# A change to a kernel

A Trainium2 kernel in Tile. Each change is traced through the code before it is run; then its result is given, and at the end why.

## The inputs

From the reference program:

~~~python
D_MODEL = 1024
BATCH = 1
SEQ = 512
DEPTH = 1
DEC_BATCH = 8
DEC_SEQ = 8
PAST_LEN = 2048
PAGE_SIZE = 128
BRANCH_W = D_MODEL // 2
N_BRANCH = 3
RET_HEADS = 4
RET_DV = BRANCH_W // RET_HEADS
RET_DK = RET_DV // 2
RET_W = RET_HEADS * RET_DV
RET_CHUNK = 128
ATT_HEADS = 8
ATT_KV_HEADS = 2
ATT_DH = BRANCH_W // ATT_HEADS
WINDOW = 128
CONV_DIM = BRANCH_W
CONV_W = 3
D_FF = 4 * D_MODEL
D_PLE = 256
EPS = 1e-6
IN_SPLITS = (RET_HEADS * RET_DK, RET_HEADS * RET_DK, RET_W, RET_W,
             ATT_HEADS * ATT_DH, ATT_KV_HEADS * ATT_DH, ATT_KV_HEADS * ATT_DH,
             CONV_DIM, CONV_DIM, CONV_DIM, N_BRANCH * D_MODEL)
N_IN = sum(IN_SPLITS)
kernel_name = 'hybrid_retention_swa_shortconv_decoder_step'
_drawn_inputs = setup_inputs
def setup_inputs(seed: int = 0) -> dict:
    key = jax.random.key(seed)
    ks = jax.random.split(key, 24)
    f32 = jnp.float32
    win = min(WINDOW, PAST_LEN)
    def nrm(k, shape, scale):
        return jax.random.normal(k, shape, f32) * scale
    def gain(k):
        return 1.0 + 0.05 * jax.random.normal(k, (DEPTH, D_MODEL), f32)
    return {
        'x_prompt': nrm(ks[0], (BATCH, SEQ, D_MODEL), 1.0),
        'x_sample': nrm(ks[1], (DEC_BATCH, DEC_SEQ, D_MODEL), 1.0),
        'p_prompt': nrm(ks[2], (DEPTH, BATCH, SEQ, D_PLE), 1.0),
        'p_sample': nrm(ks[3], (DEPTH, DEC_BATCH, DEC_SEQ, D_PLE), 1.0),
        'state_ret': nrm(ks[4], (DEPTH, DEC_BATCH, RET_HEADS, RET_DK, RET_DV), 1.0),
        'cache_win_k': nrm(ks[5], (DEPTH, DEC_BATCH, win, ATT_KV_HEADS, ATT_DH), 1.0),
        'cache_win_v': nrm(ks[6], (DEPTH, DEC_BATCH, win, ATT_KV_HEADS, ATT_DH), 1.0),
        'state_conv': nrm(ks[7], (DEPTH, DEC_BATCH, CONV_W - 1, CONV_DIM), 1.0),
        'g_mix_pre': gain(ks[8]),
        'w_in': nrm(ks[9], (DEPTH, D_MODEL, N_IN), D_MODEL ** -0.5),
        'conv_w': nrm(ks[10], (DEPTH, CONV_W, CONV_DIM), CONV_W ** -0.5),
        'attn_sinks': nrm(ks[11], (DEPTH, ATT_HEADS), 0.5),
        'w_branch': nrm(ks[12], (DEPTH, N_BRANCH, BRANCH_W, D_MODEL), BRANCH_W ** -0.5),
        'w_out': nrm(ks[13], (DEPTH, D_MODEL, D_MODEL), D_MODEL ** -0.5),
        'g_mix_post': gain(ks[14]),
        'g_ffn_pre': gain(ks[15]),
        'w_ff1': nrm(ks[16], (DEPTH, D_MODEL, D_FF), D_MODEL ** -0.5),
        'w_ff2': nrm(ks[17], (DEPTH, D_FF, D_MODEL), D_FF ** -0.5),
        'g_ffn_post': gain(ks[18]),
        'g_ple': gain(ks[19]),
        'w_ple_gate': nrm(ks[20], (DEPTH, D_MODEL, D_MODEL), D_MODEL ** -0.5),
        'w_ple_proj': nrm(ks[21], (DEPTH, D_PLE, D_MODEL), D_PLE ** -0.5),
    }
def setup_inputs(seed=0):
    import zlib
    import numpy as np
    out = dict(_drawn_inputs(seed))
    spreads = {}
    factors = {'attn_sinks': 4.232, 'g_ple': 23.482}
    for name, (base, spread) in spreads.items():
        noise = np.random.default_rng([zlib.crc32(name.encode()), seed]).standard_normal(out[name].shape)
        drawn = base * np.exp(spread * noise) if base else spread * noise
        out[name] = __import__('jax').numpy.asarray(drawn.astype(out[name].dtype))
    for name, factor in factors.items():
        out[name] = (out[name] * factor).astype(out[name].dtype)
    return out
~~~

## The kernel

This version passes the check below.

~~~python
from contextlib import ExitStack
import concourse.bass as bass
import concourse.tile as tile
from concourse import bass_utils, mybir
from concourse._compat import with_exitstack
F32 = mybir.dt.float32
F32R = mybir.dt.float32r
AF = mybir.ActivationFunctionType
ALU = mybir.AluOpType
AX = mybir.AxisListType
P = 128
T = 576
H = 288
NP = 512
EPS = 1e-6
SLOPES = [2.0 ** (-(h + 1)) for h in range(8)]
C_IDENT, C_DMASK, C_QDEC, C_KDEC, C_CDEC, C_DMS, C_QDS, C_KDS, C_DIST, C_ATTS, C_END = (
    0, 128, 640, 1152, 1156, 1158, 1414, 1446, 1478, 1734, 2118)
S_G, S_CW, S_SC, S_SINK, S_SINKS, S_END = 0, 40, 52, 116, 124, 125
def panels():
    out = []
    def cols(name, ms):
        for m in ms:
            out.append([(name, k, m) for k in range(8)])
    cols("rq", range(2))
    cols("rk", range(2))
    cols("rv", range(4))
    cols("rg", range(4))
    for t in range(4):
        cols("cc", [t])
        cols("ch", [t])
        cols("cb", [t])
    for n in ("conv", "ret", "att"):
        if n == "ret":
            cols("ak", [0])
            cols("av", [0])
            cols("aq", range(4))
        for mp in range(4):
            cols("g" + n, [2 * mp])
            out.append([("b" + n, k, m) for m in (2 * mp, 2 * mp + 1) for k in range(4)])
            cols("g" + n, [2 * mp + 1])
    cols("wo", range(8))
    out.append([("pp", k, m) for m in range(4) for k in range(2)])
    for c in range(4):
        cols("f1", range(8 * c, 8 * c + 8))
        out.extend([[("f2", 8 * c + k, m) for k in range(8)] for m in range(8)])
    out.append([("pp", k, m) for m in range(4, 8) for k in range(2)])
    cols("pg", range(8))
    return out
@with_exitstack
def decoder_step(ctx: ExitStack, tc: tile.TileContext, xT, pT, W, consts, smalls, s0q, s0t, ckT, cv,
                 yT, o_rp, o_rs, o_akT, o_avT, o_ck, o_cv, o_conv):
    nc = tc.nc
    V, A, G, PE = nc.vector, nc.scalar, nc.gpsimd, nc.tensor
    cpool = ctx.enter_context(tc.tile_pool(name="cpool", bufs=1))
    big = ctx.enter_context(tc.tile_pool(name="big", bufs=14))
    wst = ctx.enter_context(tc.tile_pool(name="wst", bufs=2))
    whi = ctx.enter_context(tc.tile_pool(name="whi", bufs=3))
    wlo = ctx.enter_context(tc.tile_pool(name="wlo", bufs=3))
    tmp = ctx.enter_context(tc.tile_pool(name="tmp", bufs=5))
    hlf = ctx.enter_context(tc.tile_pool(name="hlf", bufs=3))
    bgt = ctx.enter_context(tc.tile_pool(name="bgt", bufs=5))
    sml = ctx.enter_context(tc.tile_pool(name="sml", bufs=4))
    psum = ctx.enter_context(tc.tile_pool(name="psum", bufs=8, space=bass.MemoryType.PSUM))
    uid = [0]
    def nm(s):
        uid[0] += 1
        return f"{s}{uid[0]}"
    def bigt(dt=F32, s="big"):
        return big.tile([P, 4, T], dt, tag="big", name=nm(s))
    def tmpt(dt=F32):
        return tmp.tile([P, T], dt, tag="tmp", name=nm("tmp"))
    def bgtile(dt=F32):
        return bgt.tile([P, 512], dt, tag="bgt", name=nm("bgt"))
    def bank(s="ps"):
        return psum.tile([P, 512], F32, tag="ps", name=nm(s))
    def halft():
        return hlf.tile([P, H], F32, tag="hlf", name=nm("hlf"))
    class Act8:
        def __init__(self, dt=F32, s="a8", n=2):
            self.t = [bigt(dt, s) for _ in range(n)]
        def __call__(self, k):
            return self.t[k // 4][:, k % 4, :]
    plan = panels()
    wprep = {}
    def prep(j, pieces=1):
        if j >= len(plan) or j in wprep:
            return
        st = wst.tile([P, 8, P], F32, tag="wst", name=nm("wst"))
        hi = whi.tile([P, 8, P], F32R, tag="whi", name=nm("whi"))
        lo = wlo.tile([P, 8, P], F32R, tag="wlo", name=nm("wlo"))
        wprep[j] = (hi, lo)
        n = 8 // pieces
        for q in range(pieces):
            c = slice(n * q, n * q + n)
            nc.sync.dma_start(out=st[:, c, :].rearrange("p k m -> p (k m)"), in_=W[j][:, n * P * q:n * P * q + n * P])
            A.copy(out=hi[:, c, :], in_=st[:, c, :])
            V.tensor_tensor(out=lo[:, c, :], in0=st[:, c, :], in1=hi[:, c, :].bitcast(F32), op=ALU.subtract)
            yield
    pos = [0]
    def need(j):
        for _ in prep(j):
            pass
    def nextw(ahead=2):
        j = pos[0]
        for q in range(j, j + ahead + 1):
            need(q)
        pos[0] += 1
        return wprep.pop(j)
    bg = []
    def pump(n=1):
        for _ in range(n):
            while bg:
                try:
                    next(bg[0])
                    break
                except StopIteration:
                    bg.pop(0)
    def drain():
        while bg:
            pump()
    HS = (slice(0, H), slice(H, T))
    def mm(w, kw, ps, xh, xl, first, last):
        hi, lo = w
        for lhs, rhs, s, e in ((hi, xh, first, False), (hi, xl, False, False), (lo, xh, False, last)):
            for i, p in enumerate(ps):
                if p is not None:
                    PE.matmul(p[:, :H], lhsT=lhs[:, kw, :], rhs=rhs[:, HS[i]], start=s, stop=e)
    def unit(w, xh, xl, kws, ks, half=None):
        ps = [bank("pm") if half in (None, i) else None for i in range(2)]
        n = len(ks)
        for q in range(n):
            mm(w, kws[q], ps, xh(ks[q]), xl(ks[q]), q == 0, q == n - 1)
            if q % 4 == 3:
                pump()
        return ps
    def kgroup(ws, xh, xl, half=None):
        ps = [[bank("pm") if half in (None, i) else None for i in range(2)] for _ in ws]
        for k in range(8):
            for w, p in zip(ws, ps):
                mm(w, k, p, xh(k), xl(k), k == 0, k == 7)
        return ps
    sm = cpool.tile([P, S_END], F32, name="sm")
    A.dma_start(out=sm, in_=smalls)
    X = Act8(F32, "x")
    cst = cpool.tile([P, C_END], F32, name="cst")
    ident = cst[:, C_IDENT:C_IDENT + P]
    ones_d = cpool.tile([P, P], F32, name="ones_d")
    V.memset(ones_d, 1.0 / 1024.0)
    ones_h = cpool.tile([P, P], F32, name="ones_h")
    V.memset(ones_h, 1.0 / 128.0)
    mhalf = cpool.tile([P, 18], F32, name="mhalf")
    V.memset(mhalf, -0.5)
    def gain(i, k):
        return sm[:, S_G + 8 * i + k:S_G + 8 * i + k + 1]
    def rsqrt(v, w, out, c=1.0):
        nb = w // 32
        t1 = tmpt()
        V.transpose(t1[:, :w], v)
        tv = t1[:, :w].rearrange("p (b q) -> p b q", q=32)
        a = sml.tile([P, 18], F32, tag="rs_a", name=nm("rs_a"))
        b = sml.tile([P, 18], F32, tag="rs_b", name=nm("rs_b"))
        d = sml.tile([P, 18], F32, tag="rs_d", name=nm("rs_d"))
        a, b, d = a[:, :nb], b[:, :nb], d[:, :nb]
        V.tensor_scalar(a, tv[:, :, 0], EPS, None, op0=ALU.add)
        G.tensor_tensor(out=b, in0=a, in1=mhalf[:, :nb], op=ALU.pow)
        V.scalar_tensor_tensor(d, b, -0.5 * c, b, op0=ALU.mult, op1=ALU.mult)
        V.tensor_tensor(out=d, in0=d, in1=a, op=ALU.mult)
        t2 = tmpt()
        t2v = t2[:, :w].rearrange("p (b q) -> p b q", q=32)
        V.scalar_tensor_tensor(t2v, d.unsqueeze(2).to_broadcast([P, nb, 32]), 1.5 * c,
                               b.unsqueeze(2).to_broadcast([P, nb, 32]), op0=ALU.add, op1=ALU.mult)
        V.transpose(out, t2[:, :w])
    def stats(sq_sum, rb, i):
        p = bank("pb")
        PE.matmul(p[:, :H], lhsT=ones_d, rhs=sq_sum[:, HS[i]], start=True, stop=True)
        rsqrt(p[:, :H], H, rb[:, HS[i]])
    def sqsum(src, k, acc):
        if k == 0:
            A.activation(acc, src, AF.Square)
        else:
            s = tmpt()
            A.activation(s, src, AF.Square)
            V.tensor_tensor(out=acc, in0=acc, in1=s, op=ALU.add)
    def split_gain(src, gi, k, hi, lo):
        A.activation(hi, src, AF.Copy, scale=gain(gi, k))
        V.scalar_tensor_tensor(lo, src, gain(gi, k), hi.bitcast(F32), op0=ALU.mult, op1=ALU.subtract)
    def split(src, hi, lo):
        A.copy(out=hi, in_=src)
        V.tensor_tensor(out=lo, in0=src, in1=hi.bitcast(F32), op=ALU.subtract)
    def times_r(out, ps, r):
        for i in range(2):
            V.tensor_tensor(out=out[:, HS[i]], in0=ps[i][:, :H], in1=r[:, HS[i]], op=ALU.mult)
    XH, XL = Act8(F32R, "xh"), Act8(F32R, "xl")
    ss = cpool.tile([P, T], F32, tag="ss", name="ss1")
    rb = cpool.tile([P, T], F32, tag="rb", name="rb1")
    for k in range(8):
        A.dma_start(out=X(k), in_=xT[:, k, :])
    first = [prep(0, 4), prep(1, 4)]
    for k in range(8):
        if k % 2 == 0:
            for f in first:
                next(f)
        split_gain(X(k), 0, k, XH(k), XL(k))
    nc.sync.dma_start(out=cst, in_=consts)
    ps_first = kgroup([wprep.pop(0), wprep.pop(1)], XH, XL)
    pos[0] = 2
    for k in range(8):
        sqsum(X(k), k, ss)
    ident_k = list(range(8))
    ps_first.append(unit(nextw(), XH, XL, ident_k, ident_k))
    for i in range(2):
        stats(ss, rb, i)
    def z_unit():
        if ps_first:
            return ps_first.pop(0)
        return unit(nextw(), XH, XL, ident_k, ident_k)
    rq = bigt(F32, "rq")
    rk = bigt(F32, "rk")
    rv = bigt(F32, "rv")
    rg = bigt(F32, "rg")
    G.memset(rq, 0.0)
    for t in range(2):
        ps = z_unit()
        for hh in range(2):
            r = slice(64 * hh, 64 * hh + 64)
            for i in range(2):
                V.tensor_tensor(out=rq[r, 2 * t + hh, HS[i]], in0=ps[i][r, :H], in1=rb[r, HS[i]], op=ALU.mult)
    for t in range(2):
        times_r(rk[:, t, :], z_unit(), rb)
    for t in range(4):
        times_r(rv[:, t, :], z_unit(), rb)
    for t in range(4):
        z = tmpt()
        times_r(z, z_unit(), rb)
        th = tmpt()
        A.activation(th, z, AF.Tanh, scale=0.5)
        V.scalar_tensor_tensor(rg[:, t, :], th, 1.0, z, op0=ALU.add, op1=ALU.mult)
    RH, RL = bigt(F32R, "rh"), bigt(F32R, "rl")
    def ret_out(po, w, c0):
        ov = po[:, :4 * w]
        sq = bgtile()
        A.activation(sq[:, :4 * w], ov, AF.Square)
        yield
        pn = bank("pb")
        PE.matmul(pn[:, :4 * w], lhsT=ones_h, rhs=sq[:, :4 * w], start=True, stop=True)
        rs = bgtile()
        rsqrt(pn[:, :4 * w], 4 * w, rs[:, :4 * w], 0.5)
        t1 = bgtile()
        t1v = t1[:, :4 * w].rearrange("p (h i) -> p h i", h=4)
        V.tensor_tensor(out=t1v, in0=ov.rearrange("p (h i) -> p h i", h=4), in1=rg[:, :, c0:c0 + w], op=ALU.mult)
        V.tensor_tensor(out=t1[:, :4 * w], in0=t1[:, :4 * w], in1=rs[:, :4 * w], op=ALU.mult)
        split(t1v, RH[:, :, c0:c0 + w], RL[:, :, c0:c0 + w])
    def hrow(h):
        return slice(64 * (h % 2), 64 * (h % 2) + 64)
    def ret_gen():
        vt = big.tile([P, 4, T], F32, tag="big", name="vt")
        state = None
        for c in range(4):
            cs = slice(128 * c, 128 * c + 128)
            pv = bank("pb")
            for h in range(4):
                PE.transpose(pv[:, 128 * h:128 * h + 128], rv[:, h, cs], ident)
            vc = vt[:, c, :512]
            A.copy(out=vc, in_=pv)
            pst = bank("pb")
            for h in range(4):
                PE.matmul(pst[:, 128 * h:128 * h + 128], lhsT=rk[:, h // 2, cs], rhs=rq[:, h, cs],
                          start=True, stop=True)
            st = bgtile()
            V.tensor_tensor(out=st, in0=pst, in1=cst[:, C_DMASK:C_DMASK + 512], op=ALU.mult)
            pk = bank("pb")
            for hp in range(2):
                PE.transpose(pk[:, 128 * hp:128 * hp + 128], rk[:, hp, cs], ident)
            kd = bgtile()
            V.tensor_tensor(out=kd[:, :256].rearrange("p (h d) -> p h d", h=4),
                            in0=pk[:, :256].rearrange("p (h d) -> p h d", h=4),
                            in1=cst[:, C_KDEC:C_KDEC + 4].unsqueeze(2).to_broadcast([P, 4, 64]), op=ALU.mult)
            if c:
                qd = bgtile().rearrange("p (h i) -> p h i", h=4)
                V.tensor_tensor(out=qd, in0=rq[:, :, cs],
                                in1=cst[:, C_QDEC:C_QDEC + 512].rearrange("p (h i) -> p h i", h=4), op=ALU.mult)
            yield
            po = bank("pb")
            for h in range(4):
                o = po[:, 128 * h:128 * h + 128]
                PE.matmul(o, lhsT=vc[:, 128 * h:128 * h + 128], rhs=st[:, 128 * h:128 * h + 128], start=True, stop=c == 0)
                if c:
                    PE.matmul(o, lhsT=state[:, h // 2, :], rhs=qd[:, h, :], start=False, stop=True)
            yield
            pu = bank("pb")
            for h in range(4):
                PE.matmul(pu[hrow(h), 128 * (h // 2):128 * (h // 2) + 128], lhsT=kd[:, 64 * h:64 * h + 64],
                          rhs=vc[:, 128 * h:128 * h + 128], start=True, stop=True)
            new = sml.tile([P, 2, P], F32, tag="rstate", name=nm("rstate"), bufs=2)
            if c == 0:
                A.copy(out=new, in_=pu[:, :256].rearrange("p (h e) -> p h e", h=2))
            else:
                for hp in range(2):
                    V.scalar_tensor_tensor(new[:, hp, :], state[:, hp, :], cst[:, C_CDEC + hp:C_CDEC + hp + 1],
                                           pu[:, 128 * hp:128 * hp + 128], op0=ALU.mult, op1=ALU.add)
            state = new
            yield from ret_out(po, 128, 128 * c)
            yield
        G.dma_start(out=o_rp, in_=state)
        ts = slice(NP, T)
        pv = bank("pb")
        for h in range(4):
            PE.transpose(pv[:64, 128 * h:128 * h + 128], rv[:, h, ts], ident)
        vs = bgtile()
        A.copy(out=vs[:64, :], in_=pv[:64, :])
        pst = bank("pb")
        for h in range(4):
            PE.matmul(pst[:64, 64 * h:64 * h + 64], lhsT=rk[:, h // 2, ts], rhs=rq[:, h, ts],
                      start=True, stop=True)
        st = bgtile()
        V.tensor_tensor(out=st[:64, :256], in0=pst[:64, :256], in1=cst[:64, C_DMS:C_DMS + 256], op=ALU.mult)
        qbd = st[:, 256:].rearrange("p (h b g i) -> p h b g i", h=2, b=8, g=2)
        for h in range(4):
            V.tensor_tensor(out=qbd[:, h // 2, :, h % 2, :], in0=rq[:, h, ts].rearrange("p (b i) -> p b i", b=8),
                            in1=cst[:, C_QDS + 8 * h:C_QDS + 8 * h + 8].unsqueeze(1).to_broadcast([P, 8, 8]),
                            op=ALU.mult)
        yield
        pk = bank("pb")
        for hp in range(2):
            PE.transpose(pk[:64, 128 * hp:128 * hp + 128], rk[:, hp, ts], ident)
        ks = bgtile()
        A.copy(out=ks[:64, :256], in_=pk[:64, :256])
        po = bank("pb")
        for h in range(4):
            PE.matmul(po[:, 64 * h:64 * h + 64], lhsT=vs[:64, 128 * h:128 * h + 128], rhs=st[:64, 64 * h:64 * h + 64],
                      start=h == 0, stop=False, skip_group_check=True)
        yield
        pov = po[:, :256].rearrange("p (h b i) -> p h b i", h=4, b=8)
        for hp in range(2):
            for q in range(2):
                s0 = bgtile()
                nc.sync.dma_start(out=s0, in_=s0q[:, hp, 4 * q:4 * q + 4, :].rearrange("p b e -> p (b e)"))
                for b in range(4):
                    PE.matmul(pov[:, 2 * hp:2 * hp + 2, 4 * q + b, :], lhsT=s0[:, 128 * b:128 * b + 128],
                              rhs=qbd[:, hp, 4 * q + b, :, :], start=False, stop=True, skip_group_check=True)
                yield
        yield from ret_out(po, 64, NP)
        yield
        for h in range(4):
            kx = bgtile()
            V.tensor_tensor(out=kx[:64, :].rearrange("p (b d) -> p b d", b=8),
                            in0=ks[:64, 64 * h:64 * h + 64].unsqueeze(1).to_broadcast([64, 8, 64]),
                            in1=cst[:64, C_KDS + 8 * h:C_KDS + 8 * h + 8].unsqueeze(2).to_broadcast([64, 8, 64]),
                            op=ALU.mult)
            s0 = bgtile()
            nc.sync.dma_start(out=s0, in_=s0t[:, h, :])
            yield
            pu = bank("pb")
            PE.matmul(pu, lhsT=vs[:64, 128 * h:128 * h + 128], rhs=kx[:64, :], start=True, stop=True)
            cd = float((1.0 - 2.0 ** (-5.0 - h)) ** 8)
            V.scalar_tensor_tensor(s0, s0, cd, pu, op0=ALU.mult, op1=ALU.add)
            G.dma_start(out=o_rs[:, h, :], in_=s0)
    bg.append(ret_gen())
    CH, CL = bigt(F32R, "ch"), bigt(F32R, "cl")
    co = cpool.tile([P, 4, 18], F32, name="co")
    def conv_tile(t):
        def tap(j):
            return sm[:, S_CW + 3 * t + j:S_CW + 3 * t + j + 1]
        cc = tmpt()
        times_r(cc, z_unit(), rb)
        u = tmp.tile([P, 594], F32, tag="ubuf", name=nm("ubuf"), bufs=1)
        us = u[:, 514:].rearrange("p (b j) -> p b j", j=10)
        G.memset(u[:, 0:2], 0.0)
        G.tensor_copy(out=us[:, :, 0:2], in_=sm[:, S_SC + 16 * t:S_SC + 16 * t + 16].rearrange("p (b j) -> p b j", j=2))
        z = tmpt()
        times_r(z, z_unit(), rb)
        V.tensor_tensor(out=u[:, 2:514], in0=z[:, :NP], in1=cc[:, :NP], op=ALU.mult)
        V.tensor_tensor(out=us[:, :, 2:10], in0=z[:, NP:].rearrange("p (b j) -> p b j", j=8),
                        in1=cc[:, NP:].rearrange("p (b j) -> p b j", j=8), op=ALU.mult)
        y = tmpt()
        for yv, src in ((y[:, :NP], lambda j: u[:, j:j + NP]),
                        (y[:, NP:].rearrange("p (b j) -> p b j", j=8), lambda j: us[:, :, j:j + 8])):
            A.activation(yv, src(0), AF.Copy, scale=tap(0))
            V.scalar_tensor_tensor(yv, src(1), tap(1), yv, op0=ALU.mult, op1=ALU.add)
            V.scalar_tensor_tensor(yv, src(2), tap(2), yv, op0=ALU.mult, op1=ALU.add)
        G.tensor_copy(out=co[:, t, 0:2], in_=u[:, 512:514])
        G.tensor_copy(out=co[:, t, 2:18].rearrange("p (b j) -> p b j", j=2), in_=us[:, :, 8:10])
        cb = tmpt()
        times_r(cb, z_unit(), rb)
        V.tensor_tensor(out=y, in0=y, in1=cb, op=ALU.mult)
        split(y, CH[:, t, :], CL[:, t, :])
    for t in range(4):
        conv_tile(t)
    G.dma_start(out=o_conv, in_=co)
    def grow(g):
        return slice(64 * g, 64 * g + 64)
    def softmax(sv, nh, sink, rec):
        mx = sml.tile([P, 8], F32, tag="mx", name=nm("mx"))[:, :nh]
        nmx = sml.tile([P, 8], F32, tag="nmx", name=nm("nmx"))[:, :nh]
        den = sml.tile([P, 8], F32, tag="den", name=nm("den"))[:, :nh]
        es = sml.tile([P, 8], F32, tag="es", name=nm("es"))[:, :nh]
        V.tensor_reduce(out=mx, in_=sv, axis=AX.X, op=ALU.max)
        V.tensor_tensor(out=mx, in0=mx, in1=sink, op=ALU.max)
        V.tensor_scalar(nmx, mx, -1.0, None, op0=ALU.mult)
        for h in range(nh):
            A.activation(sv[:, h, :], sv[:, h, :], AF.Exp, bias=nmx[:, h:h + 1], accum_out=den[:, h:h + 1])
        V.tensor_tensor(out=es, in0=sink, in1=nmx, op=ALU.add)
        A.activation(es, es, AF.Exp)
        V.tensor_tensor(out=den, in0=den, in1=es, op=ALU.add)
        V.reciprocal(den, den)
        for h in range(nh):
            V.tensor_scalar(sv[:, h, :], sv[:, h, :], den[:, h:h + 1], None, op0=ALU.mult)
    def att_inputs():
        akv = bigt(F32, "akv")
        ak, av = akv[:, 0, :], akv[:, 1, :]
        avt = akv[:, 2:4, :].rearrange("p a b -> p (a b)")
        aq = bigt(F32, "aq")
        times_r(ak, z_unit(), rb)
        G.dma_start(out=o_akT, in_=ak[:, 384:])
        times_r(av, z_unit(), rb)
        G.dma_start(out=o_avT, in_=av[:, 384:])
        for t in range(4):
            ps = z_unit()
            for i in range(2):
                V.scalar_tensor_tensor(aq[:, t, HS[i]], ps[i][:, :H], 0.125, rb[:, HS[i]], op0=ALU.mult, op1=ALU.mult)
        return ak, av, avt, aq
    def att_gen(ak, av, avt, aq):
        AH, AL = ahl
        for q in range(2):
            pv = bank("pb")
            cs = range(4) if q == 0 else range(4, 5)
            for i, c in enumerate(cs):
                w = 128 if c < 4 else 64
                PE.transpose(pv[:w, 128 * i:128 * i + 128], av[:, 128 * c:128 * c + w], ident)
            if q == 0:
                A.copy(out=avt[:, :512], in_=pv)
            else:
                A.copy(out=avt[:64, 512:640], in_=pv[:64, :128])
        sink = sm[:, S_SINK:S_SINK + 8]
        def scores(n):
            w = 128 if n == 0 else 256
            k0 = max(0, 128 * (n - 1))
            s = bigt(F32, "s").rearrange("p a b -> p (a b)")[:, :8 * w].rearrange("p (h k) -> p h k", h=8)
            dist = cst[:, C_DIST + 256 - w:C_DIST + 256]
            for t in range(0, 4, 2):
                p = [bank("pb") for g in range(2)]
                for i in range(2):
                    for g in range(2):
                        PE.matmul(p[g][:, i * w:i * w + w], lhsT=aq[grow(g), t + i, 128 * n:128 * n + 128],
                                  rhs=ak[grow(g), k0:k0 + w], start=True, stop=True)
                for i in range(2):
                    for g in range(2):
                        h = 4 * g + t + i
                        V.scalar_tensor_tensor(s[:, h, :], dist, -SLOPES[h], p[g][:, i * w:i * w + w],
                                               op0=ALU.mult, op1=ALU.add)
                yield
            softmax(s, 8, sink, None)
            return s
        def values(n, s):
            nk = 1 if n == 0 else 2
            po = bank("pb")
            for kh in range(nk):
                chunk = n - nk + 1 + kh
                for g in range(2):
                    pt = bank("pb")
                    for t in range(4):
                        PE.transpose(pt[:, 128 * t:128 * t + 128], s[:, 4 * g + t, 128 * kh:128 * kh + 128], ident)
                    sb = bgtile()
                    A.copy(out=sb, in_=pt)
                    yield
                    PE.matmul(po[grow(g), :], lhsT=avt[:, 128 * chunk + 64 * g:128 * chunk + 64 * g + 64], rhs=sb,
                              start=kh == 0, stop=kh == nk - 1)
            pv = po.rearrange("p (t q) -> p t q", t=4)
            cs = slice(128 * n, 128 * n + 128)
            split(pv, AH[:, :, cs], AL[:, :, cs])
        ckv = [bigt(F32, "ckv").rearrange("p a b -> p (a b)")[:, :2048] for _ in range(1)][0]
        ck = ckv[:, :1024].rearrange("p (b s) -> p b s", b=8)
        cvv = ckv[:, 1024:].rearrange("p (b s) -> p b s", b=8)
        nc.sync.dma_start(out=ck, in_=ckT)
        nc.sync.dma_start(out=cvv, in_=cv)
        aqs = avt[:, 640:896]
        V.tensor_copy(out=aqs.rearrange("p (b t i) -> p t b i", b=8, t=4),
                      in_=aq[:, :, NP:].rearrange("p t (b i) -> p t b i", b=8))
        yield
        sq = [bgtile()[:, :384].rearrange("p (n k) -> p n k", n=2) for _ in range(2)]
        for q in range(2):
            p = bank("pb")
            for n in (2 * q, 2 * q + 1):
                c0 = 192 * (n % 2)
                for j in range(4):
                    b, g = 2 * n + j // 2, j % 2
                    lhs = aqs[grow(g), 32 * b:32 * b + 32]
                    PE.matmul(p[32 * j:32 * j + 32, c0:c0 + 128], lhsT=lhs, rhs=ck[grow(g), b, :], start=True, stop=True,
                              tile_position=(64 * g, 32 * j))
                for j in range(4):
                    b, g = 2 * n + j // 2, j % 2
                    lhs = aqs[grow(g), 32 * b:32 * b + 32]
                    PE.matmul(p[32 * j:32 * j + 32, c0 + 128:c0 + 192], lhsT=lhs, rhs=ak[grow(g), NP:], start=True,
                              stop=True, tile_position=(64 * g, 32 * j))
            pq = p[:, :384].rearrange("p (n k) -> p n k", n=2)
            V.tensor_tensor(out=sq[q][:, :, :128], in0=pq[:, :, :128],
                            in1=cst[:, C_ATTS:C_ATTS + 128].unsqueeze(1).to_broadcast([P, 2, 128]), op=ALU.add)
            V.tensor_tensor(out=sq[q][:, :, 128:], in0=pq[:, :, 128:],
                            in1=cst[:, C_ATTS + 128 + 128 * q:C_ATTS + 256 + 128 * q].rearrange("p (n k) -> p n k", n=2),
                            op=ALU.add)
            softmax(sq[q], 2, sm[:, S_SINKS:S_SINKS + 1].to_broadcast([P, 2]), None)
            yield
        yield
        pt = bank("pb")
        for n in range(4):
            PE.transpose(pt[:, 128 * n:128 * n + 128], sq[n // 2][:, n % 2, :128], ident)
        sc = bgtile()
        A.copy(out=sc, in_=pt)
        pt = bank("pb")
        for n in range(4):
            PE.transpose(pt[:64, 128 * n:128 * n + 128], sq[n // 2][:, n % 2, 128:], ident)
        sn = bgtile()
        A.copy(out=sn[:64, :], in_=pt[:64, :])
        yield
        po = bank("pb")
        snv = sn.rearrange("p (n b g c) -> p n b g c", n=4, b=2, g=2)
        for g in range(2):
            PE.matmul(po[grow(g), :256].rearrange("p (a c) -> p a c", a=8), lhsT=avt[:64, 512 + 64 * g:576 + 64 * g],
                      rhs=snv[:64, :, :, g, :].rearrange("p n b c -> p (n b) c"),
                      start=True, stop=False, skip_group_check=True)
        for b in range(8):
            for g in range(2):
                c0 = 128 * (b // 2) + 64 * (b % 2) + 32 * g
                PE.matmul(po[grow(g), 32 * b:32 * b + 32], lhsT=cvv[:, b, 64 * g:64 * g + 64], rhs=sc[:, c0:c0 + 32],
                          start=False, stop=True, skip_group_check=True)
        pv = po[:, :256].rearrange("p (b t i) -> p t b i", b=8, t=4)
        y = bgtile()
        yv = y[:, :256].rearrange("p (t b i) -> p t b i", t=4, b=8)
        A.copy(out=yv, in_=pv)
        y4 = y[:, :256].rearrange("p (t c) -> p t c", t=4)
        split(y4, AH[:, :, NP:], AL[:, :, NP:])
        G.dma_start(out=o_ck, in_=ck[:, :, 8:])
        G.dma_start(out=o_cv, in_=cvv[8:, :, :])
        prev = None
        for n in range(4):
            s = yield from scores(n)
            if prev is not None:
                yield from values(n - 1, prev)
            prev = s
        yield from values(3, prev)
    acc = Act8(F32, "acc")
    MH, ML = None, None
    bh_bl = {"conv": (CH, CL), "ret": (RH, RL)}
    for n, name in enumerate(("conv", "ret", "att")):
        if n == 1:
            att_in = att_inputs()
            drain()
            ahl = bh_bl["att"] = bigt(F32R, "ah"), bigt(F32R, "al")
            bg.append(att_gen(*att_in))
        if n == 2:
            drain()
            MH, ML = Act8(F32R, "mh"), Act8(F32R, "ml")
        bh, bl = bh_bl[name]
        wb = None
        for m in range(8):
            gps = unit(nextw(), XH, XL, ident_k, ident_k)
            z = tmpt()
            times_r(z, gps, rb)
            A.activation(z, z, AF.Tanh, scale=0.5)
            if m % 2 == 0:
                wb = nextw()
            bps = unit(wb, lambda k: bh[:, k, :], lambda k: bl[:, k, :], [4 * (m % 2) + k for k in range(4)], range(4))
            dst = acc(m) if n == 0 else tmpt()
            for i in range(2):
                V.scalar_tensor_tensor(dst[:, HS[i]], z[:, HS[i]], 1.0, bps[i][:, :H], op0=ALU.add, op1=ALU.mult)
            if n:
                V.tensor_tensor(out=acc(m), in0=acc(m), in1=dst, op=ALU.add)
            if n == 2:
                A.activation(MH(m), acc(m), AF.Copy, scale=0.5)
                V.scalar_tensor_tensor(ML(m), acc(m), 0.5, MH(m).bitcast(F32), op0=ALU.mult, op1=ALU.subtract)
    X1 = Act8(F32, "x1")
    for k in range(8):
        nc.sync.dma_start(out=X1(k), in_=xT[:, k, :])
    pps = []
    def pp_inputs():
        php = bigt(F32R, "php")
        PH, PL = php[:, 0:2, :], php[:, 2:4, :]
        for k in range(2):
            t = tmpt()
            nc.sync.dma_start(out=t, in_=pT[:, k, :])
            A.activation(PH[:, k, :], t, AF.Copy, scale=0.5)
            V.scalar_tensor_tensor(PL[:, k, :], t, 0.5, PH[:, k, :].bitcast(F32), op0=ALU.mult, op1=ALU.subtract)
        return PH, PL
    def pp_unit(w, m, pp, PH, PL):
        ps = unit(w, lambda k: PH[:, k, :], lambda k: PL[:, k, :], [2 * m, 2 * m + 1], range(2))
        for i in range(2):
            A.copy(out=pp[:, m, HS[i]], in_=ps[i][:, :H])
    def addsq(ssx, src, i, first):
        if first:
            A.activation(ssx[:, HS[i]], src, AF.Square)
        else:
            t = halft()
            A.activation(t, src, AF.Square)
            V.tensor_tensor(out=ssx[:, HS[i]], in0=ssx[:, HS[i]], in1=t, op=ALU.add)
    def handover(hin, lin, evac, src, gn, tag):
        php = pp_inputs()
        pp = bigt(F32, "pp")
        pps.append(pp)
        XH, XL = Act8(F32R, "xh" + tag), Act8(F32R, "xl" + tag)
        ra = cpool.tile([P, T], F32, tag="rb", name="ra" + tag)
        rn = cpool.tile([P, T], F32, tag="rn", name="rn" + tag)
        ssn = cpool.tile([P, T], F32, tag="ssn", name="ssn" + tag)
        def residual(i, ks):
            for k in ks:
                h, t = HS[i], halft()
                V.tensor_tensor(out=t, in0=src(k)[:, h], in1=ra[:, h], op=ALU.mult)
                V.tensor_tensor(out=X1(k)[:, h], in0=X1(k)[:, h], in1=t, op=ALU.add)
                split_gain(X1(k)[:, h], gn, k, XH(k)[:, h], XL(k)[:, h])
        def squares(i):
            for k in range(8):
                addsq(ssn, X1(k)[:, HS[i]], i, k == 0)
        w = []
        for q in range(3):
            w.append(nextw())
            evac(5 + q, unit(w[q], hin, lin, ident_k, ident_k, 0), 0)
        for q in range(3):
            ps = unit(w[q], hin, lin, ident_k, ident_k, 1)
            if q == 0:
                stats(evac.ss, ra, 0)
                residual(0, range(0, 3))
            evac(5 + q, ps, 1)
            residual(0, range(3 * q, min(3 * q + 3, 8)) if q else ())
        wp = nextw()
        for m in range(4):
            pp_unit(wp, m, pp, *php)
        stats(evac.ss, ra, 1)
        squares(0)
        w = [nextw(0)]
        pa, pb = [unit(w[0], XH, XL, ident_k, ident_k, 0)], []
        w.append(nextw(0))
        w.append(nextw(0))
        residual(1, range(8))
        pa.append(unit(w[1], XH, XL, ident_k, ident_k, 0))
        stats(ssn, rn, 0)
        pa.append(unit(w[2], XH, XL, ident_k, ident_k, 0))
        squares(1)
        for q in range(3):
            pb.append(unit(w[q], XH, XL, ident_k, ident_k, 1))
        need(pos[0])
        stats(ssn, rn, 1)
        return XH, XL, rn, [[a[0], b[1]] for a, b in zip(pa, pb)]
    mix = Act8(F32, "mix")
    def evac_mix(m, ps, half=None):
        for i in range(2):
            if half in (None, i):
                A.activation(mix(m)[:, HS[i]], ps[i][:, :H], AF.Copy, scale=gain(1, m))
                addsq(evac_mix.ss, ps[i][:, :H], i, m == 0)
    evac_mix.ss = cpool.tile([P, T], F32, tag="ss", name="ss2")
    for m in range(5):
        evac_mix(m, unit(nextw(), MH, ML, ident_k, ident_k))
    XH, XL, rb, ps_first = handover(MH, ML, evac_mix, mix, 2, "2")
    f = Act8(F32, "f")
    def evac_f(m, ps, half=None, c=3):
        for i in range(2):
            if half in (None, i):
                fm = f(m)[:, HS[i]]
                if c == 0:
                    A.copy(out=fm, in_=ps[i][:, :H])
                else:
                    V.tensor_tensor(out=fm, in0=fm, in1=ps[i][:, :H], op=ALU.add)
                if c == 3:
                    addsq(evac_f.ss, fm, i, m == 0)
                    A.activation(fm, fm, AF.Copy, scale=gain(3, m))
    evac_f.ss = cpool.tile([P, T], F32, tag="ss", name="ss4")
    for c in range(4):
        FH, FL = Act8(F32R, "fh"), Act8(F32R, "fl")
        for m in range(8):
            ps = z_unit()
            t = tmpt()
            for i in range(2):
                V.scalar_tensor_tensor(t[:, HS[i]], ps[i][:, :H], 0.0, rb[:, HS[i]], op0=ALU.max, op1=ALU.mult)
            A.activation(FH(m), t, AF.Square)
            V.tensor_tensor(out=t, in0=t, in1=t, op=ALU.mult)
            V.tensor_tensor(out=FL(m), in0=t, in1=FH(m).bitcast(F32), op=ALU.subtract)
        for m in range(8 if c < 3 else 5):
            evac_f(m, unit(nextw(), FH, FL, ident_k, ident_k), None, c)
    XH, XL, rb, ps_first = handover(FH, FL, evac_f, f, 4, "3")
    for m in range(8):
        if m == 7:
            w = nextw()
            ps = [unit(w, XH, XL, ident_k, ident_k, i)[i] for i in range(2)]
        else:
            ps = z_unit()
        z = tmpt()
        for i in range(2):
            zi = z[:, HS[i]]
            V.tensor_tensor(out=zi, in0=ps[i][:, :H], in1=rb[:, HS[i]], op=ALU.mult)
            A.activation(zi, zi, AF.Tanh, scale=0.5)
            V.scalar_tensor_tensor(zi, zi, 1.0, pps[m // 4][:, m % 4, HS[i]], op0=ALU.add, op1=ALU.mult)
            V.tensor_tensor(out=X1(m)[:, HS[i]], in0=X1(m)[:, HS[i]], in1=zi, op=ALU.add)
            nc.sync.dma_start(out=yT[:, m, HS[i]], in_=X1(m)[:, HS[i]])
def _constants():
    import numpy as np
    c = np.zeros((P, C_END), np.float64)
    lg = np.log1p(-np.exp2(-5.0 - np.arange(4)))
    i = np.arange(128)
    c[:, C_IDENT:C_IDENT + P] = np.eye(P)
    diff = i[None, :] - i[:, None]
    for h in range(4):
        c[:, C_DMASK + 128 * h:C_DMASK + 128 * h + 128] = np.where(diff >= 0, np.exp(lg[h] * np.maximum(diff, 0)), 0) / 8
        r = slice(64 * (h % 2), 64 * (h % 2) + 64)
        c[:, C_QDEC + 128 * h:C_QDEC + 128 * h + 128] = np.exp(lg[h] * (i + 1.0))
        c[:, C_KDEC + h] = np.exp(lg[h] * (127.0 - i)) / 8
        c[r, C_CDEC + h // 2] = np.exp(lg[h] * 128)
        j = np.arange(64)
        same = (j[:, None] // 8 == j[None, :] // 8) & (j[None, :] >= j[:, None])
        c[:64, C_DMS + 64 * h:C_DMS + 64 * h + 64] = np.where(
            same, np.exp(lg[h] * np.maximum(j[None, :] - j[:, None], 0)), 0) / 8
        c[:, C_QDS + 8 * h:C_QDS + 8 * h + 8] = np.exp(lg[h] * (np.arange(8) + 1.0))
        c[:64, C_KDS + 8 * h:C_KDS + 8 * h + 8] = np.where(
            j[:, None] // 8 == np.arange(8)[None, :], np.exp(lg[h] * (7.0 - j % 8))[:, None], 0) / 8
    dist = 128 + i[:, None] - np.arange(256)[None, :]
    c[:, C_DIST:C_DIST + 256] = np.where((dist >= 0) & (dist < 128), dist, 1e32)
    for p in range(P):
        j, t, q = p // 32, (p % 32) // 8, p % 8
        slope = SLOPES[4 * (j % 2) + t]
        for n in range(4):
            b = 2 * n + j // 2
            o = C_ATTS + 128 + 64 * n
            dc = 128 + q - i
            c[p, C_ATTS:C_ATTS + 128] = np.where(dc < 128, -slope * dc, -1e30)
            k = np.arange(64)
            dn = q - k % 8
            c[p, o:o + 64] = np.where((k // 8 == b) & (dn >= 0), -slope * dn, -1e30)
    return c.astype(np.float32)
_OUTS = [("yT", (P, 8, T)), ("o_rp", (P, 2, P)), ("o_rs", (P, 4, 512)), ("o_akT", (P, 192)), ("o_avT", (P, 192)),
         ("o_ck", (P, 8, 120)), ("o_cv", (120, 8, P)), ("o_conv", (P, 4, 18))]
def kernel(x_prompt, x_sample, p_prompt, p_sample, state_ret, cache_win_k, cache_win_v, state_conv,
           g_mix_pre, w_in, conv_w, attn_sinks, w_branch, w_out, g_mix_post,
           g_ffn_pre, w_ff1, w_ff2, g_ffn_post, g_ple, w_ple_gate, w_ple_proj):
    import numpy as np
    import concourse.bacc as _bacc
    from concourse.bass_utils import run_bass_kernel_spmd as _run
    a = np.asarray
    def feature_major(xp, xs):
        x = np.concatenate([a(xp).reshape(NP, -1), a(xs).reshape(T - NP, -1)], axis=0)
        return np.ascontiguousarray(x.T.reshape(-1, P, T).transpose(1, 0, 2))
    w = a(w_in)[0]
    heads = [64 * (4 * g + t) + d for t in range(4) for g in range(2) for d in range(64)]
    wb = a(w_branch)[0]
    mats = {
        "rq": w[:, 0:256], "rk": w[:, 256:512], "rv": w[:, 512:1024], "rg": w[:, 1024:1536],
        "aq": w[:, 1536:2048][:, heads], "ak": w[:, 2048:2176], "av": w[:, 2176:2304],
        "cb": w[:, 2304:2816], "cc": w[:, 2816:3328], "ch": w[:, 3328:3840],
        "gret": w[:, 3840:4864], "gatt": w[:, 4864:5888], "gconv": w[:, 5888:6912],
        "bret": wb[0], "batt": wb[1][heads], "bconv": wb[2],
        "wo": a(w_out)[0], "f1": a(w_ff1)[0], "f2": a(w_ff2)[0], "pg": a(w_ple_gate)[0], "pp": a(w_ple_proj)[0],
    }
    plan = panels()
    W = np.empty((len(plan), P, 8, P), np.float32)
    for j, tiles in enumerate(plan):
        for q, (name, k, m) in enumerate(tiles):
            W[j, :, q, :] = mats[name][128 * k:128 * k + 128, 128 * m:128 * m + 128]
    s0 = a(state_ret)[0]
    sinks = a(attn_sinks)[0]
    smalls = np.concatenate(
        [a(g)[0].reshape(8, P).T for g in (g_mix_pre, g_mix_post, g_ffn_pre, g_ffn_post, g_ple)]
        + [a(conv_w)[0].reshape(3, 4, P).transpose(2, 1, 0).reshape(P, 12),
           a(state_conv)[0].reshape(8, 2, 4, P).transpose(3, 2, 0, 1).reshape(P, 64),
           np.broadcast_to(sinks[None, :], (P, 8)),
           np.broadcast_to(sinks.reshape(1, 2, 4, 1), (2, 2, 4, 8)).reshape(P, 1)], axis=1)
    arrays = {
        "xT": feature_major(x_prompt, x_sample),
        "pT": feature_major(a(p_prompt)[0], a(p_sample)[0]),
        "W": W.reshape(len(plan), P, 8 * P),
        "consts": _constants(),
        "smalls": smalls,
        "s0q": s0.reshape(8, 2, 2, 64, P).transpose(2, 3, 1, 0, 4).reshape(P, 2, 8, P),
        "s0t": s0.transpose(3, 1, 0, 2).reshape(P, 4, 512),
        "ckT": a(cache_win_k)[0].reshape(8, P, P).transpose(2, 0, 1),
        "cv": a(cache_win_v)[0].reshape(8, P, P).transpose(1, 0, 2),
    }
    arrays = {n: np.ascontiguousarray(v) for n, v in arrays.items()}
    nc = _bacc.Bacc("TRN2", target_bir_lowering=False, num_devices=1)
    args = [nc.dram_tensor("in_" + n, v.shape, F32, kind="ExternalInput").ap() for n, v in arrays.items()]
    args += [nc.dram_tensor("out_" + n, s, F32, kind="ExternalOutput").ap() for n, s in _OUTS]
    with tile.TileContext(nc) as tc:
        decoder_step(tc, *args)
    r = _run(nc, [{"in_" + n: v for n, v in arrays.items()}], core_ids=[0])
    o = {n: a(r.results[0]["out_" + n]) for n, _ in _OUTS}
    y = o["yT"].transpose(2, 1, 0).reshape(T, 1024)
    win = []
    for new, old in ((o["o_akT"], o["o_ck"].transpose(1, 2, 0)), (o["o_avT"], o["o_cv"].transpose(1, 0, 2))):
        new = new.T
        win.append((new[:128].reshape(1, 1, 128, 2, 64),
                    np.concatenate([old, new[128:].reshape(8, 8, P)], axis=1).reshape(1, 8, 128, 2, 64)))
    conv = o["o_conv"]
    conv_p = conv[:, :, :2].transpose(2, 1, 0).reshape(1, 1, 2, 512)
    conv_s = conv[:, :, 2:].reshape(P, 4, 8, 2).transpose(2, 3, 1, 0).reshape(1, 8, 2, 512)
    ret_p = o["o_rp"].reshape(2, 64, 2, P).transpose(2, 0, 1, 3).reshape(1, 1, 4, 64, P)
    ret_s = o["o_rs"].reshape(P, 4, 8, 64).transpose(2, 1, 3, 0).reshape(1, 8, 4, 64, P)
    outs = (y[:NP].reshape(1, NP, 1024), y[NP:].reshape(8, 8, 1024), ret_p, win[0][0], win[1][0], conv_p,
            ret_s, win[0][1], win[1][1], conv_s)
    return tuple(np.ascontiguousarray(v) for v in outs)
~~~

## The check

Each version is built for the chip and then run in the instruction-level simulator with its race detector on. The run must end, and the outputs must be finite and agree with the reference within bounds. A version can fail by a data race, a semaphore race, a deadlock, NaN or inf, wrong values, a read of memory that it has not written, or a refusal by the build. The simulator fills memory that was never written with NaN and refuses most reads of bytes that still belong to an earlier tile. Tile gives a tile its slot at its first write; tiles of one tag take their slots in the order in which the code first writes them, while other ready work may be reordered; a deadlock over slots is found when the kernel is built.

## Change 1, to the kernel above

~~~diff
--- before.py
+++ after.py
@@ -194,13 +194,16 @@
     XH, XL = Act8(F32R, "xh"), Act8(F32R, "xl")
     ss = cpool.tile([P, T], F32, tag="ss", name="ss1")
     rb = cpool.tile([P, T], F32, tag="rb", name="rb1")
+    first = [prep(0, 2), prep(1, 2)]
     for k in range(8):
-        A.dma_start(out=X(k), in_=xT[:, k, :])
-    first = [prep(0, 4), prep(1, 4)]
-    for k in range(8):
-        if k % 2 == 0:
-            for f in first:
-                next(f)
+        if k in (0, 4):
+            next(first[0])
+        if k in (0, 1):
+            nc.sync.dma_start(out=X(k), in_=xT[:, k, :])
+        elif k % 2 == 0:
+            nc.sync.dma_start(out=X.t[k // 4][:, k % 4:k % 4 + 2, :], in_=xT[:, k:k + 2, :])
+        if k in (0, 4):
+            next(first[1])
         split_gain(X(k), 0, k, XH(k), XL(k))
     nc.sync.dma_start(out=cst, in_=consts)
     ps_first = kgroup([wprep.pop(0), wprep.pop(1)], XH, XL)
@@ -211,7 +214,12 @@
     ps_first.append(unit(nextw(), XH, XL, ident_k, ident_k))
     for i in range(2):
         stats(ss, rb, i)
+    waiting = []
     def z_unit():
+        if waiting:
+            ps_first.append(unit(nextw(), XH, XL, ident_k, ident_k))
+            drain()
+            waiting.clear()
         if ps_first:
             return ps_first.pop(0)
         return unit(nextw(), XH, XL, ident_k, ident_k)
@@ -501,7 +509,6 @@
                             op=ALU.add)
             softmax(sq[q], 2, sm[:, S_SINKS:S_SINKS + 1].to_broadcast([P, 2]), None)
             yield
-        yield
         pt = bank("pb")
         for n in range(4):
             PE.transpose(pt[:, 128 * n:128 * n + 128], sq[n // 2][:, n % 2, :128], ident)
@@ -614,31 +621,41 @@
         for q in range(3):
             w.append(nextw())
             evac(5 + q, unit(w[q], hin, lin, ident_k, ident_k, 0), 0)
+        def later(f, *a):
+            yield
+            f(*a)
+            yield
+        bg.append(later(stats, evac.ss, ra, 0))
+        pump()
         for q in range(3):
             ps = unit(w[q], hin, lin, ident_k, ident_k, 1)
-            if q == 0:
-                stats(evac.ss, ra, 0)
-                residual(0, range(0, 3))
             evac(5 + q, ps, 1)
-            residual(0, range(3 * q, min(3 * q + 3, 8)) if q else ())
+            residual(0, ((), (0, 1), (2, 3))[q])
         wp = nextw()
-        for m in range(4):
-            pp_unit(wp, m, pp, *php)
+        pp_unit(wp, 0, pp, *php)
+        residual(0, (4, 5))
+        pp_unit(wp, 1, pp, *php)
+        residual(0, (6, 7))
+        pp_unit(wp, 2, pp, *php)
         stats(evac.ss, ra, 1)
         squares(0)
+        pp_unit(wp, 3, pp, *php)
         w = [nextw(0)]
         pa, pb = [unit(w[0], XH, XL, ident_k, ident_k, 0)], []
         w.append(nextw(0))
         w.append(nextw(0))
-        residual(1, range(8))
+        residual(1, range(4))
         pa.append(unit(w[1], XH, XL, ident_k, ident_k, 0))
         stats(ssn, rn, 0)
+        residual(1, range(4, 8))
         pa.append(unit(w[2], XH, XL, ident_k, ident_k, 0))
         squares(1)
         for q in range(3):
             pb.append(unit(w[q], XH, XL, ident_k, ident_k, 1))
         need(pos[0])
-        stats(ssn, rn, 1)
+        bg.append(later(stats, ssn, rn, 1))
+        pump()
+        waiting.append(1)
         return XH, XL, rn, [[a[0], b[1]] for a, b in zip(pa, pb)]
     mix = Act8(F32, "mix")
     def evac_mix(m, ps, half=None):
~~~

### Trace

1. Diff, in order.
 - Start: `first` uses 2 pieces instead of 4. The X loads move to the sync queue, as singles for k=0,1 and pairs for k=2,4,6. Tags touched: `big`, `wst`, `whi`, `wlo`.
 - `waiting` and a new head of `z_unit`: one extra `unit`, then `drain()`. Among its tags: `ps` (8 banks), `whi`, `wlo`.
 - `att_gen`: one bare `yield` is removed.
 - `handover`: two `stats` calls become background generators via `later`; `residual`, `pp_unit` and `squares` are re-spaced; `waiting.append(1)` is added.

2. Start loop, by hand. `prep(j, 2)` gives n = 4, so q=0 covers chunks 0-3 and q=1 covers chunks 4-7.
 - k=0: W0 first piece, X(0), W1 first piece.
 - k=1: X(1).
 - k=2: `X.t[0][:, 2:4, :]` covers X(2) and X(3).
 - k=4: W0 second piece, `X.t[1][:, 0:2, :]` covering X(4) and X(5), W1 second piece.
 - k=6: X(6) and X(7).
 - k=3, 5 and 7 load nothing, and their rows came with k-1.

 Is any `split_gain(X(k), ...)` ahead of its load? For k=7 the load was written at k=6, so none is. Both DMA sides are [128, 2, 576]. Each generator is advanced exactly twice, so no `StopIteration` escapes `next`. Both panels are complete before `kgroup([wprep.pop(0), wprep.pop(1)], ...)`. The `big` tiles here are X, XH and XL, 6 of 14 slots, so the changed first-write order waits for nothing.

3. Removed `yield` in `att_gen`. It had another `yield` directly in front of it, at the end of the q loop, so the generator reaches the transposes one pump sooner. The transposes read `sq[0]` and `sq[1]`, both finished by `softmax` earlier in the same generator. Everything is drained at `if n == 2: drain()`. No wait is lost, because Tile derives the waits from the accesses.

4. `handover`, first deferral. `later` yields, runs `f`, yields again. `bg` is empty on entry, since `att_gen` was drained. `pump()` moves to the first yield. In `unit(w[0], ..., 1)`, the pump at q=3 issues `stats(evac.ss, ra, 0)`, and the pump at q=7 ends the generator.

 Is `evac.ss` half 0 complete by then? `evac(5 + q, ..., 0)` ran for q=0,1,2 (m=5,6,7) before the append, so it is. Is `ra` half 0 written before `residual` reads it? At q=0 the residual range is `()`; the first real one is `(0, 1)` at q=1, after the stats. Banks here are the unit's one plus one for stats, well under 8.

5. Residual coverage. Half 0 runs (0,1), (2,3), (4,5), (6,7), all before `squares(0)` and before the half-0 unit reads `XH`. `stats(evac.ss, ra, 1)` follows `evac(7, ps, 1)`. Half 1 runs `range(4)` then `range(4, 8)`, both before `squares(1)` and before the half-1 units. No value is read early.

6. Second deferral. At the end, `bg.append(later(stats, ssn, rn, 1))` and `pump()` only reach the first yield, so nothing is issued. `rn` half 1 is still unwritten at the return. Is it written before its reader? The next `z_unit` sees `waiting`, runs a `unit` whose q=3 pump issues the stats, then drains. The reader in the f1 loop follows, so the value order is right.

7. Panel order in `z_unit`. `ps_first` holds f1 panels 0, 1, 2, and the appended unit is panel 3. Pops give 0, 1, 2, 3 and then m=4 continues directly. After "3" the same holds for pg, with m=7 taken by its own branch. `whi` has 3 buffers; panels 0-2 release them once the half-1 matmuls end, so panels 3-5 can be prepared.

8. Bank count at that point. `psum` has `bufs=8`, and every bank has tag `ps`, [128, 512] F32, 2 KiB, one bank. `unit(..., 0)` and `unit(..., 1)` make one bank each.
 - `pa`: 3 banks, first written and unread.
 - `pb`: 3 banks, first written and unread.
 - The appended unit has `half=None`: 2 banks, first written at q=0.

 That is 8 live banks. At q=3 of this unit, `pump()` runs `stats`: `p = bank("pb")` followed by `PE.matmul(p[:, :H], lhsT=ones_d, ...)`. This is a ninth tile. The earlier code issued this stats with 6 units' banks live, 7 in all, and created no fourth unit until earlier ones were evacuated.

9. Can one of the eight be freed first? The unit's own two banks need their remaining matmuls and then the m=3 evacuation. The six `pa`/`pb` banks are read only by the f1 loop's `V.scalar_tensor_tensor(t[:, HS[i]], ps[i][:, :H], 0.0, rb[:, HS[i]], ...)`.

 The half-0 read of unit 0 needs only `rn` half 0, which is already written. Could Tile move that read ahead of the stats matmul? Its output is `t = tmpt()`, tag `tmp`, and this read is the first write of `t`. In code order, `rsqrt` inside the pending stats first writes `t1 = tmpt()` and `t2 = tmpt()` of the same tag. First writes of one tag keep code order, so `t` must come after `t1`.

 `t1` is written by `V.transpose(t1[:, :w], v)`, which reads the stats bank `p`. `p` waits for a slot, the slot waits for the evacuation, the evacuation waits for `t1`, and `t1` waits for `p`. The cycle closes even though `tmp` has 5 slots.

10. Other escapes. The half-1 read of unit 0 needs `rn` half 1, which this same stats produces. No other reader of the six banks exists in the code. After the "3" handover the consumer is `z = tmpt()` with the same ordering, so the same cycle would stand there too.

11. Weighing. The load regrouping, the removed yield and the first deferral hold. The second deferral asks for a ninth PSUM bank while eight tiles wait behind it, on every schedule that keeps the first-write order of `ps` and `tmp`. The forecast is a slot deadlock found at the build, met first at the f1 entry. What could spoil it is only a bank release not visible in these lines.

Verdict before the run: it deadlocks (chance of passing: 6 in 100).

### Result

The version deadlocked.

~~~text
DeadlockException: Deadlock detected!
Tile pb815_6043 (needed by I-6044, InstMatmult from kernel.py::176) is waiting for a slot of tag 'ps' of pool 'psum' (bufs=8); all of that tag's slots are held by pm768_5760, pm776_5811, pm787_5870, pm795_5917, pm796_5942, pm797_5967, pm813_6017, pm814_6018.
Tile whi832_6168 (needed by I-6171, InstTensorCopy from kernel.py::97) is waiting for a slot of tag 'whi' of pool 'whi' (bufs=3); all of that tag's slots are held by whi808_6006, whi811_6012, whi826_6106.
Tile wst843_6291 (needed by I-6294, InstDMACopy from kernel.py::96) is waiting for a slot of tag 'wst' of pool 'wst' (bufs=2); all of that tag's slots are held by wst831_6167, wst837_6229.
If the tiles on a line above must be live at the same time, raise bufs= for their tag or give some of them another tag.
  line 795, in kernel: with tile.TileContext(nc) as tc:
~~~

## Trying a fix

Steps 8 and 9 found this fault. `pb815_6043` is the ninth bank, that of the deferred `stats`; `pm813_6017` and `pm814_6018` are the appended unit's two, beside six handover banks. The stats must run with only seven unit banks live, still deferred behind matmuls.

~~~diff
--- before.py
+++ after.py
@@ -218,5 +218,6 @@
     def z_unit():
         if waiting:
-            ps_first.append(unit(nextw(), XH, XL, ident_k, ident_k))
+            w = nextw()
+            ps_first.append([unit(w, XH, XL, ident_k, ident_k, i)[i] for i in range(2)])
             drain()
             waiting.clear()
~~~

The half-0 unit brings the live banks to seven, and its pump at q=3 gives the stats the eighth. `V.transpose` then frees that bank for half 1 without waiting on any f1 evacuation. The panel stays held through both halves, within `whi`'s three buffers. The same line serves the "3" handover. The count has no spare bank, and a later fault could still be hidden, but the `big` and `tmp` orders show no cycle. Chance of passing: 90 in 100.

The patched version passed the check.

The run confirms that the stats get their bank while one half of the appended unit is live, and that the build then ends, after both handovers; the patched version was not run on a chip. The patch cures the fault for the check and keeps the deferral. It gives up the halves' interleaving: half 1 now waits until `V.transpose` has read the stats bank. No run tested the change's other hunks alone.

## Why change 1 failed

The deciding rule, from the check's text, is that tiles of one tag are first written in code order, here in `ps` and in `tmp`. The `ps` line names the waiter and the holders; the `tmp` link is likely, since no line names it, and the `whi` and `wst` lines are probably panels queued behind it. Before the change, `handover` ran `stats(ssn, rn, 1)` ahead of any fourth unit's banks.

On a chip. The build stops while the instructions are being ordered, so no program exists and nothing reaches a chip.

The trace in hindsight. The forecast was right, and steps 8 and 9 decided it. The numbers of the names also settle step 11's "met first at the f1 entry": whi808 and whi811 fit panels prepared just after the six tiles of `f`, `fh` and `fl`, so this is the first handover. Step 11's doubt about an unseen bank release is settled too. Step 10's same cycle after the "3" handover was never reached in the failing build; the patched version builds through that handover with the same line mended.

To carry over. When a change defers a step that needs a PSUM bank past the creation of further banks, count the banks live at its new place, and, if they are all taken, check that some evacuation can free one without waiting for the deferred step, whether for its result or because the evacuation's output tile comes after one of the step's tiles in the first-write order of another shared tag.
